# A change to a kernel

A Trainium2 kernel in Tile. Each change is traced through the code before it is run; then its result is given, and at the end why.

## The inputs

From the reference program:

~~~python
D_MODEL = 1024
BATCH = 1
SEQ = 512
DEPTH = 1
N_META = 16
GRID_W = 64
Q_BLOCK = 128
HEAD_DIM = 64
ROPE_THETA = 10000.0
EPS = 1e-6
A_HEADS = 8
A_KV_HEADS = 2
A_GROUP = A_HEADS // A_KV_HEADS
A_WIDTH = A_HEADS * HEAD_DIM
A_KV_WIDTH = A_KV_HEADS * HEAD_DIM
B_HEADS = 4
B_VDIM = 2 * HEAD_DIM
B_WIDTH = B_HEADS * B_VDIM
MIX_WIDTH = A_WIDTH + B_WIDTH
IN_WIDTH = A_WIDTH + 2 * A_KV_WIDTH + 3 * B_WIDTH
D_FF = -(-8 * D_MODEL // (3 * 256)) * 256
MLA_HEADS = 8
MLA_Q_RANK = 384
MLA_KV_RANK = 256
MLA_NOPE_DIM = 64
MLA_ROPE_DIM = 32
MLA_V_DIM = 64
MLA_QK_DIM = MLA_NOPE_DIM + MLA_ROPE_DIM
FOX_HEADS = 8
FOX_HEAD_DIM = 64
FOX_WIDTH = FOX_HEADS * FOX_HEAD_DIM
MIX_WIDTH_2 = MLA_HEADS * MLA_V_DIM + FOX_WIDTH
BLOCK_Q = 128
IN_SPLITS = (MLA_Q_RANK, MLA_KV_RANK, MLA_ROPE_DIM, FOX_WIDTH, FOX_WIDTH, FOX_WIDTH, FOX_HEADS)
IN_WIDTH_2 = sum(IN_SPLITS)
PEER_HEADS = 8
N_KEYS = 128
N_EXPERTS = N_KEYS * N_KEYS
PEER_QDIM = 256
PEER_HALF = PEER_QDIM // 2
def setup_inputs(seed=0):
    out = dict(first_inputs(seed))
    for name, value in second_inputs(seed + 1).items():
        if name != "x":
            out[name + "_2"] = value
    return out
def setup_inputs(seed=0):
    import zlib
    import numpy as np
    out = dict(_drawn_inputs(seed))
    spreads = {}
    factors = {'a_q_norm_g': 8.0,
     'a_k_norm_g': 8.0,
     'b_lambda_k1': 8.0,
     'b_lambda_q2': 8.0,
     'b_ada_2': 7.54,
     'norm1_g_2': 8.0,
     'mla_qa_g_2': 8.0,
     'mla_kva_g_2': 8.0,
     'w_uq_2': 2.899,
     'mla_q_g_2': 8.0,
     'mla_k_g_2': 8.0,
     'fox_q_g_2': 8.0,
     'fox_k_g_2': 8.0,
     'norm2_g_2': 8.0}
    for name, (base, spread) in spreads.items():
        noise = np.random.default_rng([zlib.crc32(name.encode()), seed]).standard_normal(out[name].shape)
        drawn = base * np.exp(spread * noise) if base else spread * noise
        out[name] = __import__('jax').numpy.asarray(drawn.astype(out[name].dtype))
    for name, factor in factors.items():
        out[name] = (out[name] * factor).astype(out[name].dtype)
    return out
~~~

## The kernel

This version passes the check below. Parts that the changes do not touch are left out, as marked.

~~~python
import math
from contextlib import ExitStack
import numpy as np
import concourse.bass as bass
import concourse.tile as tile
from concourse import mybir
F32 = mybir.dt.float32
F32R = mybir.dt.float32r
BF16 = mybir.dt.bfloat16
I32 = mybir.dt.int32
U32 = mybir.dt.uint32
AF = mybir.ActivationFunctionType
# ... lines 13 to 16 left out
P = 128
NTOK = 512
NMETA = 16
NKEY = NTOK + NMETA
HK = NKEY // 2
EPS = 1e-6
NF = 22
FH = NF // 2
NE2 = 128
EARLY = 24
NS = 128
TD = NTOK - NS
NROW = 6
QW = 0.95
# ... lines 31 to 37 stand in the diff
_VECS = ["ga", "gf", "g1", "g2", "bada", "gqa", "gkva", "gsub", "foxq", "foxk", "mlaq", "mlak", "bf"]
_VW = {"ga": 8, "gf": 8, "g1": 8, "g2": 8, "bada": 48, "gqa": 3, "gkva": 2, "gsub": 1, "foxq": 1, "foxk": 1,
       "mlaq": 1, "mlak": 1, "bf": 1}
def _blocks(w, nb):
    k = w.shape[0] // P
    return w.reshape(k, P, nb, P).transpose(2, 1, 0, 3).reshape(nb, P, k * P)
# ... lines 44 to 50 left out
def _arrays(i):
# ... lines 52 to 58 left out
    def heads(w, lo, n):
        return w[:, lo:lo + 64 * n].reshape(w.shape[0], n, 64)[:, :, split].reshape(w.shape[0], 64 * n)
    qa, ka, va = heads(w, 0, 8), heads(w, 512, 2), w[:, 640:768]
    qb, kb, vb = heads(w, 768, 8), heads(w, 1280, 8), w[:, 1792:2304]
    parts = [np.concatenate([ka, va], 1), qa]
    for u in range(2):
        s = slice(256 * u, 256 * u + 256)
        parts += [np.concatenate([kb[:, s], vb[:, s]], 1), qb[:, s]]
# ... lines 67 to 73 stand in the diff
    out["w_dn"] = _chunks(wd)
    wa = f["w_ada_2"].T.reshape(24, 2, P, 1024).transpose(0, 2, 1, 3).reshape(24, P, 2048)
    out["w_ada"] = wa
    w = f["w_in_2"]
    cq, ckv, kpe, fq, fk, fv, fl = np.split(w, np.cumsum([384, 256, 32, 512, 512, 512]), axis=1)
    kf = np.concatenate([kpe, fl, np.zeros((1024, 88), w.dtype)], 1)
    out["w_in2a"] = _chunks(np.concatenate(list(_blocks(np.concatenate([cq, ckv, kf], 1), 6)), 1))
    parts = []
    for u in range(2):
        s = slice(256 * u, 256 * u + 256)
# ... lines 84 to 118 left out
    a = np.concatenate([a, np.zeros((NMETA, 32), np.float32)], 0)
    invb = th ** (-np.arange(0, 64, 2, dtype=np.float32) / np.float32(64))
    b = np.concatenate([np.arange(NMETA, NKEY), np.arange(NMETA)]).astype(np.float32)[:, None] * invb
    pad = np.zeros((5 * P - NKEY, 32), np.float32)
    tab = []
    for x in (a, b):
        for fn in (np.cos, np.sin):
            tab.append(np.concatenate([fn(x), pad], 0).reshape(5, P, 32).transpose(1, 0, 2).reshape(P, 160))
# ... lines 127 to 129 left out
class Stream:
    def __init__(self, nc, raw, ring, depth):
        self.nc, self.raw, self.ring, self.depth = nc, raw, ring, depth
        self.entries, self.pieces = [], []
        self.loaded, self.split, self.freed = 0, 0, 0
# ... lines 135 to 137 left out
    def add(self, ap, widths, act=None, slow=0):
        first = len(self.pieces)
        e = len(self.entries)
        off = 0
        for w in widths:
            self.pieces.append((e, off, w, act, slow > 0 and len(self.pieces) % slow == 0))
            off += w
        self.entries.append((ap, off))
        self.left[e] = len(widths)
        return first
    def widen(self, extra):
        self.extra, self.nraw, self.third = extra, 3, self.loaded % 3
    def reserve(self, e):
        t = self.raw.tile([P, 2048], F32, tag="raw", name="raw")
        self.tiles[e] = t
        self.loaded = e + 1
        return t
    def load(self):
        while self.loaded < len(self.entries):
            e = self.loaded
# ... lines 158 to 160 left out
            if self.extra is not None and e % 3 == self.third:
# ... lines 162 to 164 left out
            self.nc.sync.dma_start(out=t[:, :w], in_=ap)
            self.tiles[e] = t
            self.loaded += 1
    def pump(self, n=99):
        nc = self.nc
        self.load()
# ... lines 171 to 177 stand in the diff
                act(src)
                self.parts[j] = None
            else:
                hi = self.ring.tile([P, 1024], F32R, tag="wh", name="wh")
                lo = self.ring.tile([P, 1024], F32R, tag="wl", name="wl")
                nc.scalar.copy(out=hi[:, :w], in_=src)
                (nc.gpsimd if slow else nc.vector).tensor_tensor(out=lo[:, :w], in0=src, in1=hi[:, :w].bitcast(F32),
                                                                 op=OP.subtract)
                self.parts[j] = (hi, lo)
            self.left[e] -= 1
            self.split += 1
            n -= 1
            self.load()
    def get(self, j):
        while self.split <= j:
            before = self.split
            self.pump(1)
            assert self.split > before, (j, self.split, self.freed)
        return self.parts[j]
    def free(self, j):
        self.freed = max(self.freed, j)
        while self.freed < len(self.pieces) and self.pieces[self.freed][3] is not None and self.freed < self.split:
            self.freed += 1
def _merge(main, filler):
    free = 0.0
    for c in main:
        free += c
        while free > 0:
            f = next(filler, None)
            if f is None:
                break
            free -= f
    for _ in filler:
        pass
def _pipeline(n, stages):
    for i in range(n + max(l for _, l in stages)):
# ... lines 214 to 217 left out
def _run(gen):
    while True:
        try:
            next(gen)
        except StopIteration as e:
            return e.value
class Program:
# ... lines 225 to 227 left out
    def build(self):
        tc, nc = self.tc, self.nc
        with ExitStack() as ctx:
# ... lines 231 to 239 left out
            self.pss = ent(name="pss", bufs=2, space=PSUM)
# ... lines 241 to 253 left out
    def bank(self, shape=(P, 512), name="b"):
        return self.psb.tile(list(shape), F32, tag="b", name=name)
    def bank2(self, name="s2"):
        return self.pss.tile([P, 2, 512], F32, tag="s2", name=name)
    def weave(self, main, slack):
        for i in main:
            self.at_step = i + 1
            self.spare = min(self.spare, 2.0) + slack(i)
            while self.spare > 0 and self.fill():
                pass
    def fill(self):
        us = next(self.filler, -1.0)
        if us < 0:
            return False
        self.spare -= us
        return True
    def since(self, step):
# ... lines 271 to 278 stand in the diff
        mm(out=out, lhsT=a[0], rhs=b[1], start=False, stop=False)
        mm(out=out, lhsT=a[1], rhs=b[0], start=False, stop=stop)
    def rsqrt(self, out, v, n):
        np_ = v.shape[0]
        self.nc.gpsimd.tensor_tensor(out=out, in0=v, in1=self.mhalf[:np_, :n], op=OP.pow)
    def constants(self):
# ... lines 285 to 299 left out
        nv = sum(_VW.values())
        self.vt = cp.tile([P, nv], F32, name="vecs")
        nc.scalar.dma_start(out=self.vt, in_=d["vecs"])
        self.v, o = {}, 0
        for n in _VECS:
            self.v[n] = self.vt[:, o:o + _VW[n]]
            o += _VW[n]
        self.mod = cp.tile([P, 48], F32, name="mod")
# ... lines 308 to 316 stand in the diff
                                 start=j == 0, stop=j == len(acc) - 1)
        v = self.small(n)
        nc.vector.tensor_scalar(out=v, in0=ps[:, :n, 0], scalar1=1.0 / width, scalar2=EPS, op0=OP.mult, op1=OP.add)
        r = self.cp.tile([P, n], F32, name=name)
        self.rsqrt(r, v, n)
        return r
# ... lines 323 to 328 left out
    def spread(self, r, n, ps):
        self.nc.tensor.matmul(out=ps[:, :n * P], lhsT=self.ones, rhs=self.diag(r, n), start=True, stop=True)
    def program(self):
        nc, d = self.nc, self.d
        self.st = st = Stream(nc, self.rawp, self.ringp, 5)
        ch = lambda name: [d[name][i] for i in range(d[name].shape[0])]
        two = [1024, 1024]
        self.pc = pc = {}
        pc["in"] = [st.add(a, two) for a in ch("w_in")][0]
        xts = [self.slot([P, 4, NKEY], name=f"xt{i}") for i in range(2)]
        self.constants()
        first = st.reserve(0)
        for i in range(2):
            s = slice(1024 * i, 1024 * i + 1024)
            nc.sync.dma_start(out=first[:, s], in_=d["w_in"][0][:, s])
# ... lines 344 to 346 left out
        pc["out"] = [st.add(a, two) for a in ch("w_out")][0]
        gu, dn, ada = ch("w_gu"), ch("w_dn"), ch("w_ada")
        pc["gu"], pc["dn"] = {}, {}
        self.n_ada = 0
        na = 0
        for h in range(2):
            for f in range(FH):
                pc["gu"][h * FH + f] = st.add(gu[h * FH + f], two)
# ... lines 355 to 357 left out
            if h == 0:
                first = [st.add(dn[i], two) for i in range(5)]
                first.append(st.add(dn[5][:, 0:1024], [1024]))
                pc["dn"][0] = first[0]
            else:
                first = [st.add(dn[5][:, 1024:2048], [1024])]
                first += [st.add(dn[i], two) for i in range(6, 11)]
                pc["dn"][1] = first[0]
# ... lines 366 to 370 left out
        pc["in2a"] = [st.add(a, two) for a in ch("w_in2a")][0]
        pc["in2f"] = [st.add(a, two) for a in ch("w_in2f")][0]
        pc["mla"] = [st.add(a, [576, 512]) for a in ch("w_mla")]
        pc["o"] = [st.add(a, two) for a in ch("w_o")][0]
        pc["pq"] = [st.add(a, two, slow=2) for a in ch("w_pq")][0]
        pu, pv = ch("pu"), ch("pv")
        pc["u"], pc["w"] = {}, {}
        for g in range(EARLY):
            pc["u"][g] = st.add(pu[g], two, slow=1)
        early, late = list(range(EARLY)), list(range(EARLY, 64))
        self.order = []
        while early or late:
            n = 2 if early else 4
            self.order += early[:2] + late[:n]
            early, late = early[2:], late[n:]
        for i, g in enumerate(self.order):
            n = self.order[i + 1] if i < 63 else 0
            if n >= EARLY:
                pc["u"][n] = st.add(pu[n], two, slow=3)
            pc["w"][g] = st.add(pv[g], two, slow=3)
# ... lines 391 to 408 left out
    def block1(self, xts):
        nc, st, d = self.nc, self.st, self.d
        ga = self.v["ga"]
        self.ah = [self.slot([P, 4, NKEY], F32R, name="ah") for _ in range(2)]
        self.al = [self.slot([P, 4, NKEY], F32R, name="al") for _ in range(2)]
# ... lines 414 to 417 left out
        xrow = [self.pt([P, 1024], name="xrow") for _ in range(5)]
        for i in range(5):
            n = P if i < 4 else NMETA
            nc.sync.dma_start(out=xrow[i][:n], in_=d["xrows"][i * P:i * P + n, :])
        for i in range(2):
            st.pump(1)
            for k in range(4 * i, 4 * i + 4):
                x = xts[i][:, k % 4, :]
                h, l = self.ah[i][:, k % 4, :], self.al[i][:, k % 4, :]
# ... lines 427 to 434 left out
        for i in range(5):
            n = P if i < 4 else NMETA
# ... lines 437 to 441 left out
        for n, c in ((P, slice(0, 4)), (NMETA, slice(4, 5))):
# ... lines 443 to 447 left out
        A, B = {"nh": 8, "dv": 64}, [{"nh": 4, "dv": 128} for _ in range(2)]
        self.late = []
        self.mixed = {}
        self.at_step, self.spare = 0, 0.0
        def constants():
            self.tab = self.rotary_tables(*loads1, self.pt)
            self.lam(lv)
        def filler():
            yield from self.proj1(A, 0, {4: constants})
# ... lines 457 to 471 stand in the diff
            pass
        self.ah = [self.slot([P, 4, NTOK], F32R, name="ah") for _ in range(2)]
        self.al = [self.slot([P, 4, NTOK], F32R, name="al") for _ in range(2)]
# ... lines 475 to 481 stand in the diff
            for j in range(2):
                self.mixed[k + 2 * i + j] = t[:, 0, j], t[:, 1, j]
    def lam(self, lv):
        nc = self.nc
        pr = self.tmp([P, 2, 64], name="lpr")
# ... lines 487 to 506 left out
    def rotary_tables(self, tr, gn, new):
        nc = self.nc
        tab = new([P, 2, 2, 4, 64], name="tab")
        meta = self.ph.tile([NMETA, 1, 2, 1, 64], F32, tag="tabm", bufs=2, name="tabm")
        for n, t, tiles, qks in ((P, tab, slice(0, 4), range(2)), (NMETA, meta, slice(4, 5), range(1, 2))):
# ... lines 512 to 525 left out
    def rotate(self, out, src, tc_, ts, n, nh, half):
        nc = self.nc
        w = 2 * half
        m1 = self.tmp([P, nh, w], name="m1")
        m2 = self.tmp([P, nh, w], name="m2")
        lead = list(src.shape[:-1])
        b = lambda t, lo, k: (t[:n, lo:lo + k].unsqueeze(1) if len(lead) == 2 else
                              t[:n, lo:lo + k].unsqueeze(1).unsqueeze(1)).to_broadcast(lead + [k])
        v = (lambda t: t[:n]) if len(lead) == 2 else (lambda t: t[:n].rearrange("p (a d) f -> p a d f", d=lead[2]))
        cut = (lambda t, lo, hi: t[:, :, lo:hi]) if len(lead) == 2 else (lambda t, lo, hi: t[:, :, :, lo:hi])
        nc.vector.tensor_tensor(out=v(m1), in0=src, in1=b(tc_, 0, w), op=OP.mult)
# ... lines 537 to 543 stand in the diff
            s = slice((k % per) * width, (k % per) * width + width)
            a = (self.ah[k // 4][:, k % 4, tok:tok + n], self.al[k // 4][:, k % 4, tok:tok + n])
# ... lines 546 to 552 stand in the diff
        nc = self.nc
        sq = self.tmp([P, nh, w], name="hsq")
        nc.scalar.activation(out=sq[:n], in_=src, func=AF.Square)
        return sq
    def head_rstd(self, sq, n, nh, by):
        nc = self.nc
# ... lines 559 to 566 left out
    def transposed(self, blocks, n, dst, tok, scale=None, rows=P):
        nc = self.nc
        nb = len(blocks)
        ps = self.bank((P, nb, P), name="tps")
        for j, s in enumerate(blocks):
            nc.tensor.transpose(out=ps[:rows, j, :n], in_=s, identity=self.ident[:n, :n])
        self.evac(dst[0][:rows, :, tok:tok + n], dst[1][:rows, :, tok:tok + n], ps[:rows, :, :n], scale)
    def evac(self, hi, lo, ps, scale=None):
        nc = self.nc
        if scale is None:
            nc.scalar.copy(out=hi, in_=ps)
            nc.vector.tensor_tensor(out=lo, in0=ps, in1=hi.bitcast(F32), op=OP.subtract)
        else:
            nc.scalar.activation(out=hi, in_=ps, func=AF.Copy, scale=scale)
            nc.vector.scalar_tensor_tensor(out=lo, in0=ps, scalar=scale, in1=hi.bitcast(F32),
                                           op0=OP.mult, op1=OP.subtract)
    def proj1(self, U, unit, then={}):
        nc, st = self.nc, self.st
        first = self.pc["in"] + (0, 6, 12)[unit]
        qfirst = first + (2 if unit == 0 else 4)
        nk = 2 if unit == 0 else 4
        dv = 128 if unit == 0 else 256
        kw = 64 * nk
        width = kw + dv
        per = 1024 // width
# ... lines 592 to 594 left out
        if unit == 0:
# ... lines 596 to 598 left out
        U["vm"] = self.ph.tile([NMETA, 256], F32, tag="vm", bufs=2, name="vm")
# ... lines 600 to 602 left out
        if unit == 0:
            U["q"] = tuple(self.slot([P, 4, NTOK], F32R, name="qt") for _ in range(2))
# ... lines 605 to 607 left out
        def keys(i, ps):
            n = P if i < 4 else NMETA
            ks = ps[:n, 0:kw].rearrange("p (h f) -> p h f", h=nk)
            ss = self.head_sq(ks, n, nk, 64)
            kr = self.tmp([P, 4, 64], name="kr")
            src = ks.unsqueeze(2).to_broadcast([n, 2, 2, 64]) if unit == 0 else ks
# ... lines 614 to 619 left out
            def scaled():
                f = self.small(4)
                if unit == 0:
# ... lines 623 to 641 left out
            def turned():
                self.transposed(self.pairs(qr, P, nb), P, U["q"], i * P)
                U["ready"] = i + 1
            return scaled, turned
        qw = 64 * nq
        for i in range(9):
# ... lines 648 to 660 stand in the diff
            if unit > 0 or i > 1:
                st.pump(2)
    def lagged(self):
        at = {}
        if len(self.late) > 0:
            at[4] = self.late[-1][0]
# ... lines 667 to 678 stand in the diff
        q = tuple(a[r, hb, t * P:t * P + P] for a in U["q"])
        for c in range(2):
            k = tuple(a[r, kb, c * HK:c * HK + HK] for a in U["k"])
            self.mm3(s[:, c, :HK], q, k, True, True)
        return s
    def neg_max(self, s, axis):
# ... lines 685 to 687 left out
    def turn1(self, p, pt, pm, s2):
        nc = self.nc
        ps = self.bank((P, 4, P), name="tp")
        m = s2[0:NMETA, 0, HK:HK + P]
# ... lines 692 to 695 left out
        nc.scalar.copy(out=pt, in_=ps)
    def turn_back(self, os, k, t, scale=None):
        ps = self.bank((P, P), name="ot")
        self.nc.tensor.transpose(out=ps, in_=os, identity=self.ident)
        hi, lo = self.mixed[k]
        self.evac(hi[:, t * P:t * P + P], lo[:, t * P:t * P + P], ps, scale)
    def attend1(self, A, B):
# ... lines 703 to 706 left out
        at = [{} for _ in todo]
        s2 = []
        def scores(i):
# ... lines 710 to 712 left out
            for hb, row, kb in ([(h // 2, 64 * (h % 2), h // 4)] if u is None else [(h, 0, h), (h, 64, h)]):
                s = self.scores1(U, hb, row, kb, t)
                s2.append(s)
                at[i]["s"].append((s[:, :, :HK], self.neg_max(s[:, :, :HK], AX.XY)))
        def exps(i):
            U, t, h, u = todo[i]
            e = at[i]
            e["sum"] = at[i - 1]["sum"] if u is None and h % 2 else self.small(2)
            e["p"] = []
            for j, (s, nb) in enumerate(e.pop("s")):
                p = self.tmp([P, NKEY], name="prob")
                c = h % 2 if u is None else j
                nc.scalar.activation(out=p.rearrange("p (a b) -> p a b", a=2), in_=s, func=AF.Exp, bias=nb,
                                     accum_out=e["sum"][:, c:c + 1])
                e["p"].append(p)
        def combine(i):
            if todo[i][3] is None:
# ... lines 730 to 733 left out
            nc.vector.reciprocal(out=r, in_=e["sum"])
            nc.vector.tensor_scalar(out=c, in0=r[:, 1:2], scalar1=e["sum"][:, 0:1], scalar2=self.nlam,
# ... lines 736 to 738 left out
        def turn(i, own, older):
            if (todo[i][3] is None) != own:
# ... lines 741 to 744 left out
            e["pm"] = self.ph.tile([NMETA, P], F32, tag="pm", bufs=3, name="pm")
            self.turn1(e.pop("p")[0], e["pt"][:, k], e["pm"], s2[older])
        def values(i):
# ... lines 748 to 750 left out
            if u is None:
                e["o"] = at[i - 1]["o"] if k else self.bank((P, 2, 64), name="o")
                o, c = e["o"][:, k], slice(64 * (h // 4), 64 * (h // 4) + 64)
            else:
                o, c = self.bank((P, P), name="o"), slice(128 * h, 128 * h + 128)
# ... lines 756 to 758 left out
            if u is None and k == 0:
                return
            e["os"] = os = self.ph.tile([P, P], F32, tag="os", bufs=4, name="os")
            if u is None:
                r = self.small(2)
                nc.vector.reciprocal(out=r, in_=e["sum"])
                nc.vector.tensor_tensor(out=os.rearrange("p (a b) -> p a b", a=2), in0=e.pop("o"),
# ... lines 766 to 770 left out
        def norm(i):
            if todo[i][3] is None:
# ... lines 773 to 778 left out
        def normed(i):
            if todo[i][3] is None:
# ... lines 781 to 783 left out
        def back(i):
            U, t, h, u = todo[i]
            if u is None:
                if h % 2:
                    if h // 2 not in self.mixed:
                        self.mix_tiles(0, 2)
                    self.turn_back(at[i].pop("os"), h // 2, t)
            else:
                k = 4 + 2 * u + h
                if k not in self.mixed:
                    self.mix_tiles(4 + 2 * u)
                self.turn_back(at[i].pop("os"), k, t, self.gsub)
        yield from _pipeline(len(todo), [(lambda i: turn(i, False, -1), 2), (scores, 0), (lambda i: turn(i, True, -2), 2),
                                         (exps, 0), (combine, 1), (values, 4), (norm, 5), (normed, 6), (back, LAST1)])
# ... lines 798 to 809 stand in the diff
                st.pump(2)
            self.add_x(dblk, ps, gate)
            if done:
                done(dblk)
    def add_x(self, k, ps, gate):
        nc, x = self.nc, self.x(k)
        if gate is None:
# ... lines 817 to 819 left out
    def split_x(self, k, g):
        nc = self.nc
        h, l = self.ah[k // 4][:, k % 4, :], self.al[k // 4][:, k % 4, :]
# ... lines 823 to 825 left out
    def square(self, k):
# ... lines 827 to 829 left out
        if k == 0:
            self.acc = [sq]
        elif k == 7:
            self.acc.append(sq)
        else:
            nc.gpsimd.tensor_tensor(out=self.acc[0], in0=self.acc[0], in1=sq, op=OP.add)
    def modulated(self, g, shift, scale, name):
# ... lines 837 to 839 left out
        r = self.rstd_cols(self.acc, 4, 1024, name + "r")
        rb = self.bank(name="rb")
        self.spread(r, 4, rb)
        self.ah = [self.slot([P, 4, NTOK], F32R, name="ah") for _ in range(2)]
        self.al = [self.slot([P, 4, NTOK], F32R, name="al") for _ in range(2)]
        for k in range(8):
            t = self.tmp([P, NTOK], name="ht")
            nc.vector.scalar_tensor_tensor(out=t, in0=self.x(k), scalar=gs[:, k:k + 1], in1=rb,
                                           op0=OP.mult, op1=OP.mult)
            h, l = self.ah[k // 4][:, k % 4, :], self.al[k // 4][:, k % 4, :]
# ... lines 850 to 868 left out
    def ffn(self):
        nc, st, pc = self.nc, self.st, self.pc
        rb = self.pt([P, NTOK], name="rbf")
        for half in range(2):
            th = [self.slot([P, 4, NTOK], F32R, name="th") for _ in range(2)]
            tl = [self.slot([P, 4, NTOK], F32R, name="tl") for _ in range(2)]
            eh = [self.pt([P, 2, NTOK], F32R, name="eh") for _ in range(2)]
# ... lines 876 to 899 stand in the diff
                nc.scalar.activation(out=s_, in_=a, func=AF.Silu)
                t = self.tmp([P, NTOK], name="su")
                nc.vector.tensor_tensor(out=t, in0=pss[1], in1=s_, op=OP.mult)
                h, l = part(th, eh, f), part(tl, el, f)
# ... lines 904 to 909 stand in the diff
            for dblk in range(8):
                ps = self.bank(name="dn")
                for f in range(FH):
                    hi, lo = st.get(pc["dn"][half] + b // 8)
                    s = slice((b % 8) * P, (b % 8) * P + P)
                    self.mm3(ps, (hi[:, s], lo[:, s]), (part(th, eh, f), part(tl, el, f)), f == 0, f == FH - 1)
                    b += 1
                    if b % 8 == 0:
                        st.free(pc["dn"][half] + b // 8)
                        st.pump(2)
                t = self.tmp([P, NTOK], name="dr")
                nc.vector.tensor_tensor(out=t, in0=ps, in1=rb, op=OP.mult)
                (nc.gpsimd if dblk < 6 else nc.vector).tensor_tensor(out=self.x(dblk), in0=self.x(dblk), in1=t, op=OP.add)
                if half == 1:
                    self.square(dblk)
        st.pump()
    def block2(self):
        nc, st, d = self.nc, self.st, self.d
# ... lines 928 to 933 left out
        U = [{} for _ in range(6)]
        self.mixed = {}
        self.late = []
        self.at_step, self.spare = 0, 0.0
        t = [self.pt([P, 2, NTOK], F32R, name="mix") for _ in range(2)]
        for k in range(2):
            self.mixed[4 + k] = t[0][:, k], t[1][:, k]
        gate = mod[:, 16:24]
        def filler():
            for u in range(2):
                yield from self.proj_fox(U[u], u)
# ... lines 945 to 951 stand in the diff
            st.pump()
            yield from self.out_part(self.pc["o"], range(4, 8), gate)
            yield from self.since(48 + LAST2)
            yield from self.out_part(self.pc["o"] + 4, range(0, 2), gate)
        self.filler = filler()
        self.weave(self.attend2(U), lambda i: 2.0 if i < 16 else 1.4)
        for _ in self.filler:
            pass
        _run(self.out_part(self.pc["o"] + 6, range(2, 4), gate, self.square))
# ... lines 961 to 1007 left out
    def compressed(self):
        nc, st = self.nc, self.st
        first = self.pc["in2a"]
# ... lines 1011 to 1015 left out
        def done(b, ps):
            if b < 5:
                acc, j = (aq, b) if b < 3 else (ak, b - 3)
                dst = self.cq if b < 3 else self.ckv
                g = (self.v["gqa"] if b < 3 else self.v["gkva"])[:, j:j + 1]
                if j == 0:
                    nc.scalar.activation(out=acc, in_=ps, func=AF.Square)
                else:
                    sq = self.tmp([P, NTOK], name="csq")
                    nc.scalar.activation(out=sq, in_=ps, func=AF.Square)
                    nc.gpsimd.tensor_tensor(out=acc, in0=acc, in1=sq, op=OP.add)
# ... lines 1027 to 1029 left out
        for grp in ((0, 1, 2), (3, 4, 5)):
            pss = [self.bank(name="c2") for _ in grp]
            for k in range(8):
                s = slice(k * P, k * P + P)
                for b, ps in zip(grp, pss):
                    hi, lo = st.get(first + b)
                    self.mm3(ps, (hi[:, s], lo[:, s]),
                             (self.ah[k // 4][:, k % 4, :], self.al[k // 4][:, k % 4, :]), k == 0, k == 7)
            st.free(first + grp[-1] + 1)
            st.pump(3)
            for b, ps in zip(grp, pss):
                done(b, ps)
        self.rq = self.rstd_cols([aq], 4, 384, "rq")
        self.rkv = self.rstd_cols([ak], 4, 256, "rkv")
# ... lines 1044 to 1048 left out
        ps = self.bank((P, 4, 40), name="kpt")
# ... lines 1050 to 1054 left out
        nc.scalar.copy(out=kcf, in_=ps)
# ... lines 1056 to 1067 left out
    def forget(self, z):
# ... lines 1069 to 1086 left out
        ps = self.bank(name="fc")[0:8]
# ... lines 1088 to 1098 left out
        for side in range(2):
# ... lines 1100 to 1105 left out
            self.frow.append(t)
    def proj_fox(self, U, unit):
        nc, st = self.nc, self.st
        first = self.pc["in2f"] + 6 * unit
        kt = self.slot([P, 2, 2, NTOK], F32R, name="kt")
        U["k"] = (kt[:, 0], kt[:, 1])
        U["v"] = self.pt([P, 4, 256], name="vt")
        qt = self.slot([P, 2, 2, NTOK], F32R, name="qt")
        U["q"] = (qt[:, 0], qt[:, 1])
        for i in range(8):
            ps = self.bank(name="pj")
# ... lines 1117 to 1129 stand in the diff
            if i < 4:
                nc.scalar.copy(out=U["v"][:, t, :], in_=ps[:, 256:512])
            u = self.head_rstd(sq, P, 4, 1.0 / 64)
            def scaled(n=n, u=u, by=1.0 if i < 4 else 0.125):
                if by != 1.0:
                    nc.vector.tensor_scalar(out=u, in0=u, scalar1=by, scalar2=None, op0=OP.mult)
# ... lines 1136 to 1140 left out
            self.late.append((scaled, turned))
            st.pump(2)
    def proj_mla(self, U, unit):
        nc, st = self.nc, self.st
        first = self.pc["mla"][unit]
        qt, kt = self.slot([P, 2, 2, NTOK], F32R, name="qt"), self.slot([P, 2, 2, NTOK], F32R, name="kt")
        U["q"], U["k"] = (qt[:, 0], qt[:, 1]), (kt[:, 0], kt[:, 1])
        if unit % 2 == 0:
            self.vm = self.pt([P, 2, 4, 128], name="vt")
        U["v"] = self.vm[:, unit % 2]
        qh, ql = st.get(first)
        kh, kl = st.get(first + 1)
        for i in range(4):
            tk = slice(i * P, i * P + P)
            pj = self.bank(name="pj")
            ps, pk = pj[:, 0:192], pj[:, 192:448]
            at = self.lagged()
            for k in range(3):
                s = slice(192 * k, 192 * k + 192)
                self.mm3(ps, (self.cq[0][:, k, tk], self.cq[1][:, k, tk]), (qh[:, s], ql[:, s]), k == 0, k == 2)
# ... lines 1161 to 1163 left out
            for k in range(2):
                s = slice(256 * k, 256 * k + 256)
                self.mm3(pk, (self.ckv[0][:, k, tk], self.ckv[1][:, k, tk]), (kh[:, s], kl[:, s]), k == 0, k == 1)
            if i == 3:
                st.free(first + 2)
# ... lines 1169 to 1175 left out
            qs, ks = qk[:, 0], qk[:, 1]
            nc.scalar.copy(out=qs[:, :, 0:64], in_=q[:, :, 0:64])
            nc.scalar.copy(out=ks[:, :, 0:64], in_=kx)
# ... lines 1179 to 1188 left out
            def scaled(i=i, qs=qs, ks=ks, u=u):
# ... lines 1190 to 1195 left out
                nc.vector.tensor_tensor(out=ks[:, :, 0:64], in0=ks[:, :, 0:64],
                                        in1=f[:, 2:4].unsqueeze(2).to_broadcast([P, 2, 64]), op=OP.mult)
                nc.vector.tensor_tensor(out=ks[:, :, 64:96], in0=self.kpr[:, i].unsqueeze(1).to_broadcast([P, 2, 32]),
                                        in1=u[:, 2:4].unsqueeze(2).to_broadcast([P, 2, 32]), op=OP.mult)
            def turned(i=i, qs=qs, ks=ks):
                self.transposed([qs[:, j, :] for j in range(2)], P, U["q"], i * P, rows=96)
                self.transposed([ks[:, j, :] for j in range(2)], P, U["k"], i * P, self.gmla[0:96], rows=96)
                U["ready"] = i + 1
            self.late.append((scaled, turned))
            st.pump(2)
            yield 0.65
    def attend2(self, units):
# ... lines 1208 to 1210 left out
        at = [{} for _ in todo]
        def scores(i):
# ... lines 1213 to 1216 left out
            at[i]["two"] = at[i - 1]["two"] if k else self.bank2()
            s = at[i]["two"][:, k, :n]
            if u < 2:
                r, blk = slice(64 * k, 64 * k + 64), h // 2
            else:
                r, blk = slice(0, 96), h
# ... lines 1223 to 1233 left out
        def exps(i):
            u, t, h = todo[i]
            e, k = at[i], h % 2
            s, nb = e.pop("s")
            n = (t + 1) * P
            e["sum"] = at[i - 1]["sum"] if k else self.small(2)
            e["p"] = self.tmp([P, n], name="prob")
            nc.scalar.activation(out=e["p"], in_=s, func=AF.Exp, bias=nb, accum_out=e["sum"][:, k:k + 1])
        def turn(i):
# ... lines 1243 to 1245 left out
            p = e.pop("p")
            ps = self.bank((P, 4, P), name="tp")
            for j in range(t + 1):
                nc.tensor.transpose(out=ps[:, j, :], in_=p[:, j * P:j * P + P], identity=self.ident)
            nc.scalar.copy(out=e["pt"][:, k, 0:t + 1, :], in_=ps[:, 0:t + 1, :])
        def values(i):
            u, t, h = todo[i]
            e, k = at[i], h % 2
            e["o"] = at[i - 1]["o"] if k else self.bank((P, 2, 64), name="ov")
# ... lines 1255 to 1257 left out
            if k:
                r = self.small(2)
                nc.vector.reciprocal(out=r, in_=e["sum"])
# ... lines 1261 to 1270 left out
        yield from _pipeline(len(todo), [(turn, 3), (scores, 0), (exps, 0), (values, 5), (back, LAST2)])
    def peer(self):
        nc, st, d, pc = self.nc, self.st, self.d, self.pc
# ... lines 1274 to 1291 left out
        for j in range(16):
            if j == 0:
                pss = [self.bank(name="qp") for _ in range(2)]
                for k in range(8):
                    s = slice(k * P, k * P + P)
                    for b in range(2):
                        hi, lo = st.get(pc["pq"] + b)
                        self.mm3(pss[b], (hi[:, s], lo[:, s]),
                                 (self.ah[k // 4][:, k % 4, :], self.al[k // 4][:, k % 4, :]), k == 0, k == 7)
            elif j >= 2:
                pss.append(self.bank(name="qp"))
                _run(self.fixed(pss[j], pc["pq"] + j, NTOK))
            st.free(pc["pq"] + j + 1)
            qp = self.tmp([P, NTOK], name="qp")
            nc.scalar.copy(out=qp, in_=pss[j])
# ... lines 1307 to 1311 left out
            st.pump(2)
        last = (15, prev)
# ... lines 1314 to 1316 left out
        self.gates_of, self.acts_of, self.loaded = {}, {}, -1
        _merge(self.gates(val, idx, last, keys), early)
        self.yres = [self.bank2(name="yres") for _ in range(2)]
        self.yres = [t[:, i, 0:TD] for t in self.yres for i in range(2)]
        self.yres += [self.bank(name="yres")[:, 0:TD] for _ in range(2)]
        self.yacc = [self.tmp([P, TD], name="yacc") for _ in range(2)]
        st.widen(lambda: self.slot([P, 2048], name="raw3"))
        w, todo = self.weights(0, self.acts_of.pop(0))
# ... lines 1325 to 1327 left out
        for i in range(64):
            self.ahead(i + 1)
# ... lines 1330 to 1334 left out
            if i < 63:
                g = self.order[i + 1]
                if g >= EARLY:
                    nxt = self.weights(i + 1, _run(self.u_phase(g, self.tick)))
                    nxt[1][0]()
                elif nxt is None:
                    nxt = self.weights(i + 1, self.acts_of.pop(i + 1))
# ... lines 1342 to 1344 left out
            at = dict(zip((3, 5), todo[1:]))
            if i == 63:
                for _ in self.rows:
                    pass
                yt = [self.bank((P, 4, P), name="yt") for _ in range(2)]
# ... lines 1350 to 1352 left out
                for k in range(8):
                    self.finish(k, slice(0, NS), yt[k // 4][:, k % 4, 0:NS])
            if i < 62 and self.order[i + 2] < EARLY:
                def at_end():
                    nonlocal nxt
                    nxt = self.weights(i + 2, self.acts_of.pop(i + 2))
# ... lines 1359 to 1366 left out
    def natural(self, i):
        nc = self.nc
        t = self.tmp([P, 4, P], name="hf")
        nc.vector.tensor_tensor(out=t, in0=self.ah[i][:, :, 0:P].bitcast(F32),
                                in1=self.al[i][:, :, 0:P].bitcast(F32), op=OP.add)
        ps = self.bank((P, 4, P), name="hn")
        for k in range(4):
            nc.tensor.transpose(out=ps[:, k, :], in_=t[:, k, :], identity=self.ident)
        nc.scalar.copy(out=self.hn[:, i * 512:i * 512 + 512].rearrange("p (a b) -> p a b", a=4), in_=ps)
    def halves(self, j, qp, keys, val, idx):
        nc = self.nc
        ps = self.bank((P, 4, P), name="sc")
# ... lines 1379 to 1381 left out
        nc.scalar.copy(out=sc, in_=ps)
        for t in (0, 2):
            self.best([(sc[:, i, :], val[:, i, j], idx[:, i, j]) for i in (t, t + 1)])
    def best(self, rows):
        nc = self.nc
        rest = [self.ph.tile([P, P], F32, tag="rest", bufs=4, name="rest")[:, 0:a.shape[-1]] for a, _, _ in rows]
# ... lines 1388 to 1391 left out
        for (a, v, ix), b in zip(rows, rest):
            nc.vector.match_replace(out=b, in_to_replace=v[:, 0:8], in_values=a, imm_value=-3e38)
        for (a, v, ix), b in zip(rows, rest):
            nc.vector.max(out=v[:, 8:16], in_=b)
        for (a, v, ix), b in zip(rows, rest):
            nc.vector.max_index(out=ix[:, 8:16], in_max=v[:, 8:16], in_values=b)
    def early_u(self):
        nc = self.nc
        for g in range(EARLY):
            ga = yield from self.u_phase(g)
            nc.scalar.dma_start(out=self.sd[g], in_=ga)
    def fixed(self, ps, j, n=TD):
        hi, lo = self.st.get(j)
        for k in range(8):
            s = slice(k * P, k * P + P)
            self.mm3(ps[:, 0:n], (hi[:, s], lo[:, s]),
                     (self.ah[k // 4][:, k % 4, NTOK - n:], self.al[k // 4][:, k % 4, NTOK - n:]), k == 0, k == 7)
            yield 0.48
    def u_phase(self, g, tick=None):
        nc, st = self.nc, self.st
        ga = self.pt([P, 2 * TD], name="ga")
        for e in range(2):
            j = self.pc["u"][g] + e
            ps = self.bank(name="ua")
            yield from self.fixed(ps, j)
            nc.scalar.activation(out=ga[:, e * TD:e * TD + TD], in_=ps[:, 0:TD], func=AF.Gelu_apprx_tanh)
            st.free(j + 1)
            st.pump(2)
# ... lines 1420 to 1422 left out
    def gates(self, val, idx, last, keys):
        nc = self.nc
        self.halves(last[0], last[1], keys, val, idx)
# ... lines 1426 to 1432 left out
        for t in range(4):
            yield from self.best_sums(val, top, topc, t)
            if t == 0:
# ... lines 1436 to 1439 left out
                yield from self.experts(sel[:, 0], ixf[:, 0], ee)
# ... lines 1441 to 1446 left out
                if NS < P:
                    yield from self.dense_gates(0, ee, gt[:, 0], NS // 32)
# ... lines 1449 to 1453 left out
        yield from self.experts(sel[:, 1], ixf[:, 1], ee)
# ... lines 1455 to 1466 left out
        self.ahead(0)
    def dense_gates(self, t, ee, gt, first):
        nc = self.nc
        ps = self.bank((P, 3, P), name="et")
# ... lines 1471 to 1474 left out
        nc.scalar.copy(out=et[:, 0:3], in_=ps)
        nc.scalar.mul(out=et[:, 3], in_=ps[:, 2], mul=-1.0)
        todo = [(blk, q) for blk in range(first, 4) for q in range(8)]
# ... lines 1478 to 1495 left out
        for n, (blk, q) in enumerate(todo):
            if q == 0:
                stage = [self.slot([P, 64, 32], name="stage") for _ in range(2)]
            if n + 1 < len(todo):
                ones(n + 1)
            o1, o2 = hot.pop(n)
            pg = self.bank((P, 4, P), name="pg")
            for i in range(4):
                nc.tensor.matmul(out=pg[:, i, :], lhsT=o1[:, i, :], rhs=o2[:, i, :], start=True, stop=True)
            for e in range(2):
                nc.scalar.copy(out=stage[e][:, :, q * 4:q * 4 + 4].rearrange("p e t -> p t e"),
# ... lines 1507 to 1569 left out
    def sparse(self):
        nc = self.nc
        buf = [self.slot([P, 2, 1024], name="rows") for _ in range(NROW // 2)]
# ... lines 1573 to 1607 left out
    def ahead(self, i):
        nc = self.nc
        for k in (i, i + 1, i + 2):
            if k >= 64 or k <= self.loaded:
                continue
            self.loaded = k
# ... lines 1614 to 1623 left out
    def weights(self, i, ga):
# ... lines 1625 to 1629 left out
        def gated():
            for e in range(2):
                a = ga[:, e * TD:e * TD + TD].rearrange("p (b t) -> p b t", b=TD // 32)
                nc.gpsimd.tensor_tensor(out=a, in0=a, in1=gt[:, :, 2 * (g % 2) + e, :], op=OP.mult)
        return (wh, wl), (gated, lambda: nc.scalar.copy(out=wh, in_=ga),
                          lambda: nc.vector.tensor_tensor(out=wl, in0=ga, in1=wh.bitcast(F32), op=OP.subtract))
    def v_phase(self, i, w, at):
        nc, st = self.nc, self.st
        j = self.pc["w"][self.order[i]]
        vv = [st.get(j), st.get(j + 1)]
        for n, k in enumerate((0, 1, 6, 2, 3, 7, 4, 5)):
            if n in at:
                at[n]()
            s = slice(k * P, k * P + P)
# ... lines 1644 to 1646 left out
            else:
                o = self.bank(name="yv")[:, 0:TD]
                f = l = True
            for e in range(2):
                c = slice(e * TD, e * TD + TD)
                self.mm3(o, (vv[e][0][:, s], vv[e][1][:, s]), (w[0][:, c], w[1][:, c]), f and e == 0, l and e == 1)
# ... lines 1653 to 1658 left out
            if n in (3, 5):
                st.pump(2)
            if i == 63:
                self.finish(k, slice(NS, NTOK), y if k >= 6 else o)
                nc.sync.dma_start(out=self.out[k * P:(k + 1) * P, :], in_=self.x(k))
            self.tick(0.96 * ROWS)
        st.free(j + 2)
        st.pump(2)
def kernel(**inputs):
    import concourse.bacc as _bacc
    from concourse.bass_utils import run_bass_kernel_spmd as _run_spmd
# ... lines 1670 to 1680 left out
~~~

## The check

Each version is built for the chip and then run in the instruction-level simulator with its race detector on. The run must end, and the outputs must be finite and agree with the reference within bounds. A version can fail by a data race, a semaphore race, a deadlock, NaN or inf, wrong values, a read of memory that it has not written, or a refusal by the build. The simulator fills memory that was never written with NaN and refuses most reads of bytes that still belong to an earlier tile. Tile gives a tile its slot at its first write; tiles of one tag take their slots in the order in which the code first writes them, while other ready work may be reordered; a deadlock over slots is found when the kernel is built.

## Change 1, to the kernel above

~~~diff
--- before.py
+++ after.py
@@ -31,7 +31,7 @@
 QR = 0.4
 ROWS = 0.28
 LAST1 = 7
-SL1 = (2.0, 5.0, 3.0, 1.5)
+SL1 = (2.1, 5.0, 1.5, 1.0)
 LAST2 = 8
 NEG = -1e30
 MAGIC = 12582912.0
@@ -67,7 +67,7 @@
     out["w_in"] = _chunks(np.concatenate([_rows(p) for p in parts], 1))
     wo = f["w_out"][0]
     out["w_out"] = np.concatenate([_chunks(np.concatenate(list(_blocks(w, 8)), 1))
-                                   for w in (wo[:512], wo[512:768], wo[768:])])
+                                   for w in (wo[:512], wo[512:])])
     wg, wu = _blocks(f["w_gate"][0], NF), _blocks(f["w_up"][0], NF)
     out["w_gu"] = np.concatenate([wg, wu], 2)
     wd = f["w_down"][0].reshape(2, FH, P, 8, P).transpose(2, 0, 3, 1, 4).reshape(P, 2 * 8 * FH * P)
@@ -171,7 +171,7 @@
         while n > 0 and self.split < len(self.pieces):
             j = self.split
             e, off, w, act, slow = self.pieces[j]
-            if j - self.freed >= self.depth or e >= self.loaded:
+            if sum(p[3] is None for p in self.pieces[self.freed:j]) >= self.depth or e >= self.loaded:
                 break
             src = self.tiles[e][:, off:off + w]
             if act is not None:
@@ -271,8 +271,10 @@
         while self.at_step < step:
             yield -1.0
     def require(self, U, t):
+        spare = self.spare
         while U.get("ready", 0) <= t:
             assert self.fill(), "the filler waits for what waits for it"
+        self.spare = max(self.spare, min(spare, 0.0))
     def mm3(self, out, a, b, start, stop):
         mm = self.nc.tensor.matmul
         mm(out=out, lhsT=a[0], rhs=b[0], start=start, stop=False)
@@ -308,9 +310,9 @@
     def row(self, lo, n):
         a = self.d["rows"][0:1, lo:lo + n]
         return bass.AP(tensor=a.tensor, offset=a.offset, ap=[[0, P], [1, n]])
-    def rstd_cols(self, acc, n, width, name):
-        nc = self.nc
-        ps = self.bank((P, 4, 96), name="ssb")
+    def rstd_cols(self, acc, n, width, name, ps=None):
+        nc = self.nc
+        ps = self.bank((P, 4, 96), name="ssb") if ps is None else ps[:, 0, 0:384].rearrange("p (a b) -> p a b", a=4)
         for i in range(n):
             for j, a in enumerate(acc):
                 nc.tensor.matmul(out=ps[:, i, :], lhsT=a[:, i * P:(i + 1) * P], rhs=self.ones[:, 0:96],
@@ -457,15 +459,12 @@
             yield from self.proj1(B[0], 1)
             yield from self.since(30)
             yield from self.proj1(B[1], 2)
-            yield from self.flush()
             st.pump()
             self.xr = [self.slot([P, 4, NTOK], name=f"xr{i}") for i in range(2)]
             for i in range(2):
                 nc.gpsimd.dma_start(out=self.xr[i],
                                     in_=d["xt"][i].rearrange("p (k t) -> p k t", k=4)[:, :, 0:NTOK])
             yield from self.out_part(self.pc["out"], range(0, 4))
-            yield from self.since(40 + LAST1)
-            yield from self.out_part(self.pc["out"] + 4, range(4, 6))
         self.filler = filler()
         self.weave(self.attend1(A, B), lambda i: SL1[0] if i < 32 else SL1[1] if i < 40 else SL1[2] if i < 48 else SL1[3])
         for _ in self.filler:
@@ -475,7 +474,7 @@
         def done(k):
             self.split_x(k, self.v["gf"])
             self.square(k)
-        _run(self.out_part(self.pc["out"] + 6, range(6, 8), done=done))
+        _run(self.out_part(self.pc["out"] + 4, range(4, 8), done=done))
     def mix_tiles(self, k, n=1):
         for i in range(n):
             t = self.slot([P, 2, 2, NTOK], F32R, name="mix")
@@ -537,7 +536,7 @@
         nc.vector.tensor_tensor(out=cut(v(m2), 0, half), in0=cut(src, half, w), in1=b(ts, 0, half), op=OP.mult)
         nc.vector.tensor_tensor(out=cut(v(m2), half, w), in0=cut(src, 0, half), in1=b(ts, half, half), op=OP.mult)
         nc.gpsimd.tensor_tensor(out=out, in0=m1[:n], in1=m2[:n], op=OP.add)
-    def products(self, ps, tok, n, first, width, per, at=None, ahead=False):
+    def products(self, ps, tok, n, first, width, per, at=None, last=False):
         st = self.st
         for k in range(8):
             hi, lo = st.get(first + k // per)
@@ -546,7 +545,8 @@
             self.mm3(ps[:n, :width], a, (hi[:, s], lo[:, s]), k == 0, k == 7)
             if at and k in at:
                 at[k]()
-            if k % 2 and ahead:
+            if last and (k + 1) % per == 0:
+                st.free(first + k // per + 1)
                 st.pump(1)
             yield 3 * max(width, 256) / 2400
     def head_sq(self, src, n, nh, w):
@@ -648,13 +648,9 @@
             ps = self.bank(name="pj")
             at = self.lagged()
             if i < 5:
-                yield from self.products(ps, i * P, P if i < 4 else NMETA, first, width, per, at, unit > 0 and i == 0)
+                yield from self.products(ps, i * P, P if i < 4 else NMETA, first, width, per, at, i == 4)
             else:
-                yield from self.products(ps, (i - 5) * P, P, qfirst, qw, 1024 // qw, at)
-            if i == 4:
-                st.free(first + width // 128)
-            if i == 8:
-                st.free(qfirst + qw // 128)
+                yield from self.products(ps, (i - 5) * P, P, qfirst, qw, 1024 // qw, at, i == 8)
             self.late.append(keys(i, ps) if i < 5 else queries(i - 5, ps))
             if i in then:
                 then[i]()
@@ -667,12 +663,6 @@
         if len(self.late) > 1:
             at[2] = self.late[-2][1]
         return at
-    def flush(self):
-        late, self.late = self.late, []
-        late[-1][0]()
-        late[-2][1]()
-        yield 1.0
-        late[-1][1]()
     def scores1(self, U, hb, row, kb, t):
         s = self.bank2()
         r = slice(row, row + 64)
@@ -798,12 +788,18 @@
     def out_part(self, first, ks, gate=None, done=None):
         st = self.st
         per = 1024 // (len(ks) * P)
+        at = {}
+        if self.late:
+            at = dict(zip((0, 2, 6), (self.late[-1][0], self.late[-2][1], self.late[-1][1])))
+            self.late = []
         for dblk in range(8):
             hi, lo = st.get(first + dblk // per)
             ps = self.bank(name="po")
             for n, k in enumerate(ks):
                 o = (dblk % per * len(ks) + n) * P
                 self.mm3(ps, (hi[:, o:o + P], lo[:, o:o + P]), self.mixed[k], n == 0, n == len(ks) - 1)
+                if at:
+                    at.pop(dblk * len(ks) + n, lambda: None)()
                 yield 0.65
             if dblk % per == per - 1:
                 st.free(first + dblk // per + 1)
@@ -876,24 +872,12 @@
             el = [self.pt([P, 2, NTOK], F32R, name="el") for _ in range(2)]
             def part(a, e, f):
                 return a[f // 4][:, f % 4] if f < 8 else e[(f - 8) // 2][:, (f - 8) % 2]
-            for f in range(FH):
-                j = pc["gu"][half * FH + f]
-                pss = []
-                for which in range(2):
-                    hi, lo = st.get(j + which)
-                    ps = self.bank(name="gu")
-                    for k in range(8):
-                        s = slice(k * P, k * P + P)
-                        self.mm3(ps, (hi[:, s], lo[:, s]),
-                                 (self.ah[k // 4][:, k % 4, :], self.al[k // 4][:, k % 4, :]), k == 0, k == 7)
-                    st.free(j + which + 1)
-                    pss.append(ps)
-                    st.pump(2)
-                if half == 0 and f == 0:
-                    r = self.rstd_cols(self.acc, 4, 1024, "rf")
-                    rb_ps = self.bank(name="rb")
-                    self.spread(r, 4, rb_ps)
-                    nc.scalar.copy(out=rb, in_=rb_ps)
+            def products(ps, j, k):
+                hi, lo = st.get(j)
+                s = slice(k * P, k * P + P)
+                self.mm3(ps, (hi[:, s], lo[:, s]), (self.ah[k // 4][:, k % 4, :], self.al[k // 4][:, k % 4, :]),
+                         k == 0, k == 7)
+            def gated(f, pss):
                 a = self.tmp([P, NTOK], name="gr")
                 nc.vector.tensor_tensor(out=a, in0=pss[0], in1=rb, op=OP.mult)
                 s_ = self.tmp([P, NTOK], name="sl")
@@ -904,6 +888,33 @@
                 nc.scalar.copy(out=h, in_=t)
                 nc.vector.tensor_tensor(out=l, in0=t, in1=h.bitcast(F32), op=OP.subtract)
                 st.pump(2)
+            for f in range(FH):
+                j = pc["gu"][half * FH + f]
+                if half == 0 and f == 0:
+                    four = [(self.bank(name="gu"), pc["gu"][i // 2] + i % 2) for i in range(4)]
+                    for k in range(8):
+                        for ps, i in four:
+                            products(ps, i, k)
+                    pss = [ps for ps, _ in four[0:2]]
+                    r = self.rstd_cols(self.acc, 4, 1024, "rf", self.bank2())
+                    st.free(j + 2)
+                    st.pump(2)
+                    rb_ps = self.bank2()[:, 0]
+                    self.spread(r, 4, rb_ps)
+                    nc.scalar.copy(out=rb, in_=rb_ps)
+                elif half == 0 and f == 1:
+                    pss = [ps for ps, _ in four[2:4]]
+                    st.free(j + 2)
+                else:
+                    pss = []
+                    for which in range(2):
+                        ps = self.bank(name="gu")
+                        for k in range(8):
+                            products(ps, j + which, k)
+                        st.free(j + which + 1)
+                        pss.append(ps)
+                        st.pump(2)
+                gated(f, pss)
                 if half == 0 and f == 2:
                     self.trig2()
             b = 0
@@ -945,7 +956,6 @@
             for u in range(4):
                 yield from self.since((16, 16, 37, 40)[u])
                 yield from self.proj_mla(U[2 + u], u)
-            yield from self.flush()
             self.xr = [self.slot([P, 4, NTOK], name=f"xr{i}") for i in range(2)]
             for k in range(8):
                 nc.gpsimd.dma_start(out=self.x(k), in_=xd[k])
@@ -1117,13 +1127,9 @@
             at = self.lagged()
             t = i % 4
             if i < 4:
-                yield from self.products(ps, t * P, P, first, 512, 2, at)
+                yield from self.products(ps, t * P, P, first, 512, 2, at, i == 3)
             else:
-                yield from self.products(ps, t * P, P, first + 4, 256, 4, at)
-            if i == 3:
-                st.free(first + 4)
-            if i == 7:
-                st.free(first + 6)
+                yield from self.products(ps, t * P, P, first + 4, 256, 4, at, i == 7)
             sq = self.head_sq(ps[:, 0:256].rearrange("p (h f) -> p h f", h=4), P, 4, 64)
             n = self.tmp([P, 4, 64], name="fn")
             nc.scalar.copy(out=n.rearrange("p h f -> p (h f)"), in_=ps[:, 0:256])
~~~

### Trace

1. The hunks, in diff order.
- `SL1`: filler budget per attention step. Items i < 32 get 2.1, 32–39 keep 5.0, then 1.5 and 1.0.
- `w_out`: the last two 256-row parts become one 512-row part.
- `pump`: the depth test counts only pieces without `act`; tags `wh`, `wl`, `raw`.
- `require`: debt made by forced filling is forgiven.
- `rstd_cols`: optional `ps`, a `bank2` half viewed as [P, 4, 96].
- block1 filler: `flush`, `since(40 + LAST1)` and the 4–5 out part go; the tail runs `out_part(... + 4, range(4, 8))`.
- `products`: `ahead` becomes `last`, freeing each piece after its last use.
- `proj1`, `proj_fox`: pass `last`, drop their own frees.
- `flush` removed; `out_part` runs the late closures at matmul steps 0, 2, 6.
- `ffn`: the first four gate/up products interleave over four `b` banks; `rstd_cols` and `spread` use `bank2`.
- block2 filler: `flush` removed.

2. Does the new `w_out` layout match its reader? For `wo[512:]`, `_blocks(w, 8)` has k = 4 and gives 8 blocks of [128, 512], 4096 columns in all, as the first half does. With four ks, `per = 1024 // 512 = 2`, so pieces first+4 to first+7 are read, with `o = (dblk % 2 * 4 + n) * P`, at most 896. Last free: first+8. Layout and indices agree.

3. Can the ring overfill with the new depth test? Only pieces without `act` take `wh`/`wl` tiles, and the sum over `pieces[freed:j]` counts exactly those. At most five are outstanding, as `Stream(..., 5)` allowed before. `get` can only find the new test looser. What the `act` closures do is left out.

4. Does `last` free too early? Unit 0 keys: width 256, per 4, frees first+1 at k=3 and first+2 at k=7. Units 1 and 2: width 512, per 2, frees first+1..first+4 at k = 1, 3, 5, 7. Queries: 512 wide ends at qfirst+4, 256 wide at qfirst+2. Fox: first+4, then first+6. These equal the removed frees, and each comes after the `mm3` that last uses the piece, on the last token tile. Closed.

5. `ffn` start. Four `gu` tiles sit in tag `b` while the column sums behind `r` and `rb_ps` go to `s2`, so no fifth `b` bank is asked for before `gated(0)`. Four weight pieces are live, within five. `ps[:, 0, 0:384]` is 1536 bytes, inside one 2 KiB bank; `rb_ps` is 512 fp32, one bank. The Trainium skill states that a starting matmul clears bits over its whole bank, not data; each column group here finishes before the next starts, so nothing is lost. `rb` is copied before `gated` reads it. f=1 takes `four[2:4]`, whose weights are freed by `st.free(j + 2)`. Sound.

6. Late closures in `out_part`: keys 0, 2, 6 of `dblk * len(ks) + n` run the last scale, the second-last turn and the last turn, in the old order. They need the first out part to start before B[1] tiles 2 and 3 are required; `require` can pull it through `fill`. Ordering holds for these closures.

7. What keeps the first out part behind the writes of `self.mixed[0..3]`? In the filler, between `yield from self.proj1(B[1], 2)` and `yield from self.out_part(self.pc["out"], range(0, 4))` stands no `since`. Only the budget separates them. The writer is `back`, at lag `LAST1 = 7`. Items 0–31 belong to A; item 31 is the last, so it is h=7, t=3, whose `turn_back(..., h // 2, t)` writes tokens 384–511 of `mixed[3]`. That happens in pipeline iteration 38. The old gate `since(40 + LAST1)` = 47 fits a yield after iteration i with `at_step = i + 1`, though the body of `_pipeline` is left out.

8. Costs. `products` yields 0.32 at widths up to 256 and 0.64 at 512. A: 5·8·0.32 + 4·8·0.64 = 33.28. B[0] and B[1]: 5·8·0.64 + 4·8·0.32 = 35.84 each.

9. Budget before the change. Forced filling for A left its debt in `spare`. A plus B[0] cost 69.12. At 2.0 per item, 64 is supplied through i=31, and 69 through i=32, so B[1] starts only about i=33. B[1] plus the flush yield brings 105.96; supply is 104 through i=39 and 109 or less thereafter (3.0 per item). The out part therefore started about i=40, after iteration 38.

10. Budget after the change. The forced fill for tile 0 runs keys, two queries and three products of the third: 12.8 + 10.24 + 1.92 = 24.96. The new last line of `require` then restores `spare` to `min(spare, 0.0)`, zero at the start. Remaining of A and B[0]: 8.32 + 35.84 = 44.16, which 2.1 per item covers by about i=21. The filler then stands at `since(30)` yielding -1.0, and `spare` saturates at `min(spare, 2.0) + 2.1` = 4.1.

11. From i=29, `at_step` is 30 and B[1] starts. Supply: 4.1 at i=29, 2.1 each at 30 and 31 (8.3), then 5.0 each: 13.3 at 32, 18.3, 23.3, 28.3, 33.3 at 36, 38.3 at 37. B[1] ends at 35.84, so during i=37 there is 2.46 left.

12. Does that reach the fourth matmul group? After `proj1` returns, `st.pump()` and the `xr` DMAs carry no yield. Then `out_part` with dblk=0: n=0 leaves 1.81, n=1 1.16, n=2 0.51. That is still positive, so n=3 is issued, leaving -0.14. It is `self.mm3(ps, ..., self.mixed[3], ...)`, over all 512 tokens.

13. Is the last tile of `mixed[3]` written by then? Iteration 37 runs `back(30)`, an even h, which does nothing for A. `back(31)` comes one iteration later. `mixed[0..2]` had their last writes from items 25, 27 and 29, in iterations 32, 34 and 36 with tiles as the outer loop; the order of `todo` is left out, but item 31 is last in either order of pairs and tiles. So the matmul is traced before the only write of those 128 columns. Dependencies follow traced order; the later write becomes a write after read. Nothing supplies the bytes.

14. Could a forced fill alter this? B[0]'s last turn runs in the second key tile of B[1], within about 7 of the 8.3 supplied by i=31, so B[0] forces nothing; B[1] is asked for at i=40. Forced fills for A before i=24 only bring B[0]'s end forward, still behind `since(30)`. The count stands.

15. Block2: `out_part` also takes over the late closures, and the later part keeps `since(48 + LAST2)`. The gates around its first part are partly left out; no finding.

16. Weighing: weights, ring, banks and normalisation hold. The fault is the out projection overtaking A's last `turn_back`: `mixed[3]` columns 384–511 are read unwritten, in slot memory that is fresh or an earlier tile's. It depends on traced order, so it should be met on every schedule. A refused or NaN-filled read is expected before wrong output values are compared. The remaining doubt is the unprinted pipeline body and the 0.51 margin at n=3.

Verdict before the run: it reads memory that it has not written, or goes out of bounds (chance of passing: 12 in 100).

### Result

The version read memory that it had not written, or went out of bounds.

~~~text
RuntimeError: Attempt to read data for sbuf tensor mix_992 (id: 199) accessed memory that's potentially conflicting with
  - xt1_87 (line 245, 
~~~

## Trying a fix

Steps 7, 12 and 13 found it: `mix_992` (id 199) is likely the tile holding `mixed[3]`, read before `back(31)`, while its bytes still conflict with `xt1_87`, line 245; the message then breaks off. Needed: a gate opening at `at_step` 32 + 7 = 39. Block2's `since(40)` already covers 32 + `LAST2`.

~~~diff
--- before.py
+++ after.py
@@ -465,4 +465,5 @@
                 nc.gpsimd.dma_start(out=self.xr[i],
                                     in_=d["xt"][i].rearrange("p (k t) -> p k t", k=4)[:, :, 0:NTOK])
+            yield from self.since(32 + LAST1)
             yield from self.out_part(self.pc["out"], range(0, 4))
         self.filler = filler()
~~~

Iteration 38 runs `back(31)` and then sets `at_step` to 39, so the projection is traced after every write of `mixed[0..3]`. B[1] is first asked for at item 40, when the gate is open and `require` can still fill. The late closures wait about one iteration longer, holding their temporaries; B[0]'s already waited longer at `since(30)` in a version that built. The remaining risk is a hidden fault in block2 or `ffn`. Chance of passing: 84 in 100.

The patched version passed the check.

The run confirms the gate; the patched version was not run on a chip. The patch cures the fault; by step 12's count it moves the first four matmul groups from i=37 to i=38. "The late closures wait about one iteration longer" fits the first two; the last turn, at index 6, falls in i=38 either way. That iteration 38 ends A's writes rests on the left-out `_pipeline` and `todo`. No hunk was proven alone.

## Why change 1 failed

Tile takes dependences from the access history in traced order: a consumer traced before its producer gets no read-after-write dependence on it. Before the change only the budget kept the order: the part began about i=40. The new last line of `require` forgives the debt and brings that start to i=37; with the debt kept, the new `SL1` supplies 97.2 through i=37, short of the 104.96 that the three projections cost. The loss of the `yield 1.0` in `flush` counts too; kept, it would put n=3 in i=38. A chip (not run) would be harmed: the projection would multiply stale bytes.

The trace in hindsight. One figure is false: step 9's "109 or less thereafter" should be 107 through i=40 and 110 through i=41, which leaves its "about i=40" standing. Steps 10 to 13 decided it, and their counts hold. Since the one added gate delays only the first `out_part` and the patched version passes, the unwritten read lies in that part, which agrees with step 12's count but does not measure its 0.51 margin; the message alone does not say which of `mixed[0]` to `mixed[3]` was read. Steps 7 and 13 leaned on the left-out `_pipeline` and `todo`. Step 15 left block2 open, though its printed `since(40)` equals 32 + `LAST2`; the patched version keeps those lines. No second fault showed.

To carry over. When a change alters the time budget that interleaves a filler with a pipeline, recompute the step at which each ungated consumer is first traced and compare it with its producer's lagged stage.
